# A change to a kernel

A Trainium2 kernel in raw Bass. Each change is traced through the code before it is run; then its result is given, and at the end why.

## The inputs

From the reference program:

~~~python
D_MODEL = 1024
BATCH = 1
SEQ = 256
DEPTH = 1
CHUNK = 128
N_SGU_GROUPS = 8
SGU_WIDTH = D_MODEL
SGU_GROUP_DIM = SGU_WIDTH // N_SGU_GROUPS
N_HEADS = 8
HEAD_DIM = 128
ATTN_WIDTH = N_HEADS * HEAD_DIM
Q_BLOCK = 128
D_FF = -(-8 * D_MODEL // (3 * 256)) * 256
EPS = 1e-6
_IN_SIZES = (SGU_WIDTH, SGU_WIDTH, ATTN_WIDTH, ATTN_WIDTH, ATTN_WIDTH, D_MODEL, D_MODEL, N_HEADS)
IN_WIDTH = sum(_IN_SIZES)
IN_SPLITS = tuple(int(s) for s in np.cumsum(_IN_SIZES)[:-1])
GRID_W = 64
N_MEM = 256
HEAD_DIM_2 = 64
MIX_WIDTH = D_MODEL
POOL_WIDTH = MIX_WIDTH // 4
POOL_WINDOWS = (2, 4, 8, 16)
POOL_GROUP = POOL_WIDTH // len(POOL_WINDOWS)
MLSTM_WIDTH = MIX_WIDTH // 4
MLSTM_HEADS = MLSTM_WIDTH // HEAD_DIM_2
MLSTM_CHUNK = 128
MLSTM_CONV = 5
ATTN_Q_WIDTH = MIX_WIDTH // 2
ATTN_Q_HEADS = ATTN_Q_WIDTH // HEAD_DIM_2
ATTN_KV_HEADS = ATTN_Q_HEADS // 4
ATTN_KV_WIDTH = ATTN_KV_HEADS * HEAD_DIM_2
ROPE_THETA = 10000.0
IN_COLS = sum(IN_SPLITS_2)
CA_HEADS = 4
N_EXPERTS = 16
def setup_inputs(seed=0):
    out = dict(first_inputs(seed))
    for name, value in second_inputs(seed + 1).items():
        if name != "x":
            out[name + "_2"] = value
    return out
def setup_inputs(seed=0):
    import zlib
    import numpy as np
    out = dict(_drawn_inputs(seed))
    spreads = {}
    factors = {'norm_mix_g_2': 2.904,
     'pool_scale_2': 4.181,
     'mlstm_norm_g_2': 6.765,
     'q_norm_g_2': 8.0,
     'k_norm_g_2': 8.0,
     'norm_mem_g_2': 8.0,
     'norm_ffn_g_2': 3.372}
    for name, (base, spread) in spreads.items():
        noise = np.random.default_rng([zlib.crc32(name.encode()), seed]).standard_normal(out[name].shape)
        drawn = base * np.exp(spread * noise) if base else spread * noise
        out[name] = jnp.asarray(drawn.astype(out[name].dtype))
    for name, factor in factors.items():
        out[name] = (out[name] * factor).astype(out[name].dtype)
    return out
~~~

## The kernel

This version passes the check below. Parts that the changes do not touch are left out, as marked.

~~~python
from contextlib import ExitStack
import numpy as np
import concourse.bass as bass
from concourse import mybir
F32 = mybir.dt.float32
F32R = mybir.dt.float32r
ALU = mybir.AluOpType
ACT = mybir.ActivationFunctionType
AX = mybir.AxisListType
P = 128
TOK, D = 256, 1024
TT = TOK // P
KT = D // P
NC = 512
# ... lines 15 to 26 left out
NE, CAP, EFF = 16, 32, 2048
# ... lines 28 to 35 left out
BODY = 2
# ... lines 37 to 92 left out
def build(nc, A, out):
    ctx = ExitStack()
    with ctx:
# ... lines 96 to 98 left out
        def sig(name):
            if name not in sems:
                sems[name] = ctx.enter_context(nc.semaphore(name))
            return sems[name]
# ... lines 103 to 119 left out
        with ExitStack() as parts:
            for region, width, dt in (("ring", SLOTS * SLOT, F32), ("split", 4 * HALF, F32R), ("big", 3 * TT * D, F32R),
# ... lines 122 to 126 left out
                as_f32r[region] = parts.enter_context(nc.sbuf_tensor(f"{region}_r", [P, width], dt))
# ... lines 128 to 133 left out
        round_r, c_pair, m_pair = (as_f32r[region] for region in ("round", "c_pair", "m_pair"))
# ... lines 135 to 156 left out
        def R(name, w=P, parts=P, off=0):
            return round_r[0:parts, RCOL[name] + off:RCOL[name] + off + w]
        ident = C("ident")
# ... lines 160 to 252 left out
        psB = ctx.enter_context(nc.psum_tensor("psB", [P, 4, NC], F32))
# ... lines 254 to 263 left out
        def add(name, parts, halves=None):
# ... lines 265 to 278 left out
        def add_cols(name, w, c0, n=NC, halves=None):
# ... lines 280 to 379 left out
        def _(sp):
            sp.dma_start(ident, A["consts"][:, 0:P]).then_inc(sig("ident_vecs_loaded"), 16)
# ... lines 382 to 407 left out
            def expert_load(n, e=None):
# ... lines 409 to 422 left out
                if s is None:
                    for i, count, dst in SPREAD:
                        c0, c1 = int(i * NC), int((i + count) * NC)
                        sp.dma_start(dst, src[:, c0:c1]).then_inc(expert_signal(n, True), 16)
# ... lines 427 to 441 left out
            sp.wait_ge(*lo_signal(pieces["wo"][-1][0]))
# ... lines 443 to 446 left out
            sp.wait_ge(sig("piece_used"), pieces["wo"][0][0] + 1)
            expert_load(8)
            after_slot(sp, "wo")
# ... lines 450 to 471 left out
        def _(pe):
# ... lines 473 to 546 left out
            def feat_major_wide(ps, name, tag=None):
                for b in range(2):
# ... lines 549 to 555 left out
                    for f in range(2):
# ... lines 557 to 560 left out
                        if tag and b == 0 and f == 0:
                            for i, x_ready in enumerate(("xh_ready", "xl_ready")):
                                for k in range(KT):
                                    pe.wait_ge(sig(x_ready), SPLIT_TURNS.index(tag) * 4 + k // 2 + 1)
                                    pe.matmul(dst[:, i * TOK:(i + 1) * TOK], hi[:, k, fs], HTS[i][:, k, :],
                                              start=(i == 0 and k == 0), stop=False, skip_group_check=True)
                        else:
                            for k in range(KT):
                                pe.matmul(dst, hi[:, k, fs], HTW[:, k, :], start=(k == 0), stop=False, skip_group_check=True)
                        if f == 0:
                            pe.wait_ge(*lo_signal(n))
                        for k in range(KT):
                            ins = pe.matmul(dst[:, 0:TOK], lo[:, k, fs], HTS[0][:, k, :], start=False, stop=(k == KT - 1),
                                            skip_group_check=True)
                    ins.then_inc(sig("piece_used"), 1)
            def keep_warm(spare, n, src=None):
                for _ in range(n):
                    pe.matmul(spare, ident, C("le", spare.shape[1]) if src is None else src, start=True, stop=True)
            def gate_partials(first, n, ps, tag=None):
                for i, x_ready in enumerate(("xh_ready", "xl_ready")):
                    for k in range(KT):
# ... lines 582 to 584 left out
                        ins = pe.matmul(ps[c:c + 32, 0, 0:TOK], GATE_W[:, o:o + 32], HTS[i][:, k, :].bitcast(F32),
                                        start=(i == 0 and k < 4), stop=(i == 1 and k >= 4), skip_group_check=True)
                return ins
            def transposes(tag, src, made=None, tiles=range(KT)):
                for t in range(TT):
# ... lines 590 to 595 left out
                    for k in tiles:
                        ins = pe.transpose(psB[:, k // 2, (k % 2) * TOK + t * P:(k % 2) * TOK + (t + 1) * P],
                                           src[:, t, k * P:(k + 1) * P], ident)
                        if t == TT - 1 and k % 2 == 1:
                            ins.then_inc(sig("turned"), 1)
            def turn_tile(tag, ps, t, x_ready):
                for k in range(KT):
                    pe.wait_ge(sig(x_ready), 2 * t + k // (KT // 2) + 1)
                    ins = pe.transpose(ps[:, k // 2, (k % 2) * TOK + t * P:(k % 2) * TOK + (t + 1) * P],
                                       X[:, t, k * P:(k + 1) * P], ident)
                    if k % 2 == 1 and t == 1:
                        ins.then_inc(sig("turned"), 1)
            def warm_up(n):
                for _ in range(n):
                    pe.matmul(psA[:, 1, 0:TOK], c_pair[:, 0:P], c_pair[:, :], start=True, stop=True)
# ... lines 611 to 613 left out
            pe.transpose(psA[:, 0, 0:NROW], VROWS, C("ident", NROW, NROW)).then_inc(sig("cols_tr"), 1)
# ... lines 615 to 651 left out
            def scores1(grp):
                for b in range(4):
# ... lines 654 to 656 left out
                        pe.wait_ge(sig("consts_rounded"), 1)
                        pe.wait_ge(sig("c_ready"), 1)
                        pe.wait_ge(sig("k_ready"), 1)
                        pe.wait_ge(sig("q_ready"), 1)
                    else:
                        pe.wait_ge(sig("p1_exp"), 4)
                        pe.wait_ge(sig("k_ready"), 2)
                    for t in range(TT):
# ... lines 665 to 672 stand in the diff
                if grp == 1:
                    pe.wait_ge(sig("pt1_ready"), 1)
                    pe.wait_ge(sig("yb_ready"), 1)
                for b in range(4):
                    h = 4 * grp + b
                    for j in range(3):
                        ins = pe.transpose(psB[:, b, j * P:(j + 1) * P], PB[:, h, j * P:(j + 1) * P], ident)
                ins.then_inc(sig("pt1_tr"), 1)
# ... lines 681 to 766 left out
            upper = [(0, 2, le2[:, hi_t]), (1, 2, C("le")), (1, 3, ler2[:, hi_t]), (0, 3, C("le_rev")), (1, 0, ident), (0, 1, C("anti"))]
            both = [(0, 2, le2, slice(0, TOK)), (1, 3, ler2, slice(0, TOK)), (1, 2, C("le"), hi_t), (0, 3, C("le_rev"), hi_t)]
            lower = [(0, 2, le2[:, lo_t]), (1, 3, ler2[:, lo_t]), (0, 0, ident), (1, 1, C("anti"))]
            for i in range(6):
                if i < 4:
                    t, c, m, cs = both[i]
                    pe.matmul(psB[0:8, 2, cs], GPv[:, t, c, :], m, start=(i == 0), stop=(i == 3), skip_group_check=True)
                    t, c, m = lower[i]
                    pe.matmul(psB[32:40, 0, lo_t], GPv[:, t, c, :], m, start=(i == 0), stop=(i == 3), skip_group_check=True)
                t, c, m = upper[i]
                ins = pe.matmul(psB[64:72, 0, hi_t], GPv[:, t, c, :], m, start=(i == 0), stop=(i == 5), skip_group_check=True)
# ... lines 778 to 780 left out
            for t in range(TT):
                ins = pe.transpose(psB[:, 0, t * P:(t + 1) * P], ROWS4[:, t * P:(t + 1) * P], ident)
            ins.then_inc(sig("tk8_tr"), 1)
            tok_major_split(0, "mvo", rows=(1,))
            def ml_products(pair):
# ... lines 786 to 793 left out
                ins.then_inc(sig("ml_mm"), 1)
            def ml_masks(h):
                ps = ML_SPREAD[h % 2]
                if h >= 2:
                    pe.wait_ge(sig("ex_ready"), 2 * (h - 1))
                for d, mask in enumerate(("neg_lt", "neg_gt")):
                    r = M_PAIR[d]
                    sel = R("sel", P, P, (4 * d + h) * P)
# ... lines 802 to 811 stand in the diff
                for d in range(2):
                    base = d * 130
                    a = AM[h % 2][:, d, :]
                    if d == 0:
                        parts = [(0, [(0, 0)]), (1, [(P, 0), (TOK, 1)])]
                    else:
                        parts = [(0, [(0, 0), (P, 1)]), (1, [(TOK, 1)])]
                    for t, terms in parts:
                        for i, (c0, s) in enumerate(terms):
                            ins = pe.matmul(products[:, base + t * 65:base + (t + 1) * 65], a[:, c0:c0 + P],
# ... lines 822 to 838 left out
            for b in range(2):
                for part in range(2):
                    cs = slice(part * TOK, (part + 1) * TOK)
                    for j, x, w, _ in passes("akvup", b, HTS, count=(part == 0)):
                        for t in range(TT):
                            for k in range(h):
                                ins = pe.matmul(psA[:, 2 + part, t * TOK:(t + 1) * TOK], x[:, b * h + k, t * P:(t + 1) * P], w[:, k, cs],
                                                start=(b == 0 and j == 0 and t == 0 and k == 0), stop=(b == 1 and j == 2 and k == h - 1),
                                                skip_group_check=True)
# ... lines 848 to 853 left out
            for i in range(4):
                for t in range(TT):
                    ins = pe.transpose(psB[:, i // 2, (i % 2) * TOK + t * P:(i % 2) * TOK + (t + 1) * P], RQ[:, t, i, :], ident)
# ... lines 857 to 860 left out
            for i in range(2):
                for s in range(TT):
                    for b in range(2):
                        g = 2 * i + b
                        ins = pe.matmul(psA[64 * b:64 * b + 64, 0, i * TOK:(i + 1) * TOK], UP[:, s, g * 64:(g + 1) * 64], band[:, g, s, :],
                                        start=(s == 0), stop=(s == 1), skip_group_check=True)
            ins.then_inc(sig("pool_mm"), 1)
            pe.wait_ge(sig("rope_ready"), 3)
            for t in range(TT):
                ins = pe.transpose(psB[:, 2, t * P:(t + 1) * P], RQ[:, t, 4, :], ident)
# ... lines 871 to 886 left out
            def at_turn(i):
# ... lines 888 to 891 left out
                for g in range(AT_KV):
                    pe.wait_ge(sig("p2_ready"), 2 * i + g + 1)
                    for t in range(TT):
                        for k in range(2):
                            ins = pe.transpose(psB[:, 2 + g, k * TOK + t * P:k * TOK + (t + 1) * P],
                                               P2[:, 2 * (i % 2) + g, t, k * P:(k + 1) * P], ident)
                    ins.then_inc(sig("pt2_tr"), 1)
            def at_values(i):
                pe.wait_ge(sig("pt2_ready"), 2 * i + 2)
                for k in range(2):
                    for g in range(AT_KV):
                        ins = pe.matmul(psB[64 * g:64 * g + 64, 2, 0:TOK], AV[:, k, g * 64:(g + 1) * 64], PT2[:, g, k, :],
                                        start=(k == 0), stop=(k == 1), skip_group_check=True)
# ... lines 905 to 967 left out
            for t in range(TT):
                for i in range(2):
                    ins = pe.transpose(psB[:, 0, i * TOK + t * P:i * TOK + (t + 1) * P], YM[:, t, i * P:(i + 1) * P], ident)
# ... lines 971 to 974 left out
            def turn_last(t, ks):
                for k in ks:
                    ins = pe.transpose(turned_last(t, k // 2)[:, (k % 2) * P:(k % 2 + 1) * P], X[:, t, k * P:(k + 1) * P], ident)
                    if k % 2 == 1:
                        ins.then_inc(sig("turned"), 1)
            def residual_sum(c, t, half):
                sl = slice(half * TOK, (half + 1) * TOK)
                return pe.matmul(psA[:, 2 * c + t, sl], ident, X[:, t, c * NC + sl.start:c * NC + sl.stop], start=(half == 0), stop=(half == 1),
                                 skip_group_check=True)
# ... lines 984 to 996 left out
            def ca_turn(h):
# ... lines 998 to 1000 left out
                for t in range(TT):
                    for k in range(2):
                        ins = pe.transpose(psA[:, 2 + h % 2, k * TOK + t * P:k * TOK + (t + 1) * P],
                                           P3[:, h, t, k * P:(k + 1) * P], ident)
# ... lines 1005 to 1013 left out
            def ca_out(h):
                n = pieces["wo"][h // 2][0]
                w_hi, w_lo = ((W_HI, W_LO)[i][n % 2].rearrange("p (k n) -> p k n", k=2) for i in range(2))
                if h % 2 == 0:
                    if h == 0:
                        assert where["wo"] == used[0]
# ... lines 1020 to 1064 left out
            for k in range(KT):
                wait_h("n5", k, 1)
                j = k % 4
                ins = pe.matmul(psB[32 * j:32 * j + 32, 0, 0:TOK], WR[:, k, :], HT5[:, k, :],
                                start=(k < 4), stop=(k >= 4), skip_group_check=True)
# ... lines 1070 to 1079 left out
            for t in range(TT):
                ins = pe.transpose(psB[0:NE, 1, t * P:(t + 1) * P], AFF[:, t, :], ident)
# ... lines 1082 to 1088 left out
            for t in range(TT):
                ins = pe.transpose(psB[:, 2, t * NE:(t + 1) * NE], TKW[:, t * P:(t + 1) * P], C("ident", NE, NE))
# ... lines 1091 to 1096 left out
            def gather(c0, bank=3, ks=range(KT)):
                for k in ks:
                    for t in range(TT):
                        ins = pe.matmul(psB[:, bank, TOK + k * CAP:TOK + (k + 1) * CAP], XN[:, t, k * P:(k + 1) * P],
                                        SEL[:, t, c0:c0 + CAP] if type(c0) is int else SEL[:, t, bass.ds(c0, CAP)], start=(t == 0), stop=(t == 1))
# ... lines 1102 to 1109 left out
            def expert_pair(e=None):
                for q in range(BODY):
# ... lines 1112 to 1124 left out
                    for k in range(GU_SLOTS):
# ... lines 1126 to 1139 left out
                        if k == 3:
# ... lines 1141 to 1143 left out
                            for t in range(TT):
                                ins = pe.matmul(psB[:, 3, t * P:(t + 1) * P], GSC[:, t, :, :].rearrange("p r n -> p (r n)"),
                                                ident, start=True, stop=True)
# ... lines 1147 to 1161 left out
                    for j in range(DN_SLOTS):
                        if end and 0 < j < DN_SLOTS - 1:
                            keep_warm(psB[:, 3, 0:TOK], j)
                        for c2 in range(2):
# ... lines 1166 to 1169 left out
                            for n in range(2):
                                for r in range(2):
                                    c = 2 * c2 + r
                                    g = 2 * n + r
                                    if w[2 * c + n] is None:
                                        for h in range(2):
                                            ins = pe.matmul(psB[32 * g:32 * g + 32, 2, h * TOK:(h + 1) * TOK],
                                                            HTE[:, c, 32 * j:32 * j + 32], SPREAD[h - 2][2],
                                                            start=False, stop=False, skip_group_check=True)
                                        continue
                                    ins = pe.matmul(psB[32 * g:32 * g + 32, 2, :], HTE[:, c, 32 * j:32 * j + 32], w[2 * c + n],
                                                    start=(j == 0 and c2 == 0), stop=(j == DN_SLOTS - 1 and c2 == 1),
                                                    skip_group_check=True)
                        ins.then_inc(sig("slot_used"), 1)
                    pe.wait_ge(sig("e_dn"), pair_count(e, BODY, q + 1))
                    for n, t in LAST_SUMS:
                        pe.matmul(psA[:, 2 * n + t, :], GC[64 * n:64 * n + 64, t, :], DN[64 * n:64 * n + 64, :],
                                  start=False, stop=True, skip_group_check=True).then_inc(sig("sums"), 1)
# ... lines 1188 to 1192 left out
        def _(act):
# ... lines 1194 to 1200 left out
            def stream_square(x_ready, i, junk):
                t, c0, n = ((0, 0, D), (1, 0, NC), (1, NC, NC))[i]
                act.wait_ge(sig(x_ready), i + 2)
                a.activation(junk[i], X[:, t, c0:c0 + n], ACT.Square, accum_out=SS[:, i:i + 1]).then_inc(sig("squares"), 1)
            def split_hi(name, b=None):
                for n, view in pieces[name] if b is None else pieces[name][b:b + 1]:
                    i = where[name]
                    act.wait_ge(loaded_sem(i), loaded_no(i))
                    if n >= 2:
                        act.wait_ge(sig("piece_used"), n - 1)
                    a.copy(W_HI[n % 2].rearrange("p (k n) -> p k n", k=view.shape[1]), view).then_inc(sig("hi_ready"), 1)
# ... lines 1212 to 1223 left out
            a.activation(junkA[:, 0:1], c_pair[:, 0:1].bitcast(F32), ACT.Square)
# ... lines 1225 to 1230 left out
            split_hi("vs0", 1)
# ... lines 1232 to 1239 left out
            split_hi("vs1")
            act.wait_ge(sig("root_ready"), 1)
            from_pair(0, "vs", VS, ACT.Gelu_apprx_tanh, "vs_gelu")
            split_hi("u0")
# ... lines 1244 to 1246 left out
            a.copy(R("ident"), ident).then_inc(sig("consts_rounded"), 1)
# ... lines 1248 to 1252 left out
            split_hi("u1")
            from_pair(0, "u", YA, ACT.Gelu_apprx_tanh, "u_gelu")
            split_hi("ga0")
            from_pair(1, "u", YA, ACT.Gelu_apprx_tanh, "u_gelu")
            split_hi("ga1")
            from_pair(0, "ga", SG, ACT.Sigmoid, "ga_sig")
            split_hi("q0")
# ... lines 1260 to 1263 left out
            split_hi("q1", 0)
            part_of("q", 0, QT)
            split_hi("q1", 1)
            split_hi("k0", 0)
            part_of("q", 1, QT)
            split_hi("k0", 1)
            split_hi("k1", 0)
            part_of("k", 0, KTt)
            split_hi("k1", 1)
            split_hi("va0", 0)
            part_of("k", 1, KTt)
            split_hi("va0", 1)
# ... lines 1276 to 1288 left out
            split_hi("va1")
            exp1(1)
            split_hi("gb0")
            turned1(0)
            split_hi("gb1")
            act.wait_ge(sig("yag_ready"), 2)
            from_pair(0, "gb", SG, ACT.Sigmoid, "gb_sig")
            split_hi("wout0", 0)
# ... lines 1297 to 1300 left out
            split_hi("wout0", 1)
            operand_hi("mg", banks=(2, 3))
            split_hi("wout1")
# ... lines 1304 to 1310 left out
            split_hi("gu0", 0)
            post_squares(1)
            split_hi("gu0", 1)
# ... lines 1314 to 1323 left out
            for c in range(N_GU):
# ... lines 1325 to 1329 left out
                split_hi(f"gu{c + 1}" if c + 1 < N_GU else "down0", 0)
# ... lines 1331 to 1336 left out
                split_hi(f"gu{c + 1}" if c + 1 < N_GU else "down0", 1)
            for i in range(4, FFT, 4):
                split_hi(f"down{i // 4}")
# ... lines 1340 to 1345 left out
            split_hi("mqk")
# ... lines 1347 to 1365 left out
            split_hi("mvo", 0)
            taps(1)
            split_hi("mvo", 1)
# ... lines 1369 to 1371 left out
            split_hi("aq", 0)
# ... lines 1373 to 1383 left out
            def ml_exp(h):
                ps = ML_SPREAD[h % 2]
                for d in range(2):
                    act.wait_ge(sig("ml_mm"), 5 * (h // 2) + (d + 1, d + 4)[h % 2])
                    if h >= 2:
                        act.wait_ge(sig("am_ready"), 2 * (h - 2) + d + 1)
                    for s in range(TT):
                        c0, n = ((0, TOK), (TOK, P))[s] if d == 0 else ((0, P), (P, TOK))[s]
                        col = (2 * d + s) * 8 + 4 * d + h
                        ins = a.activation(EX[h % 2][:, d, c0:c0 + n], ps[:, d, c0:c0 + n], ACT.Exp, bias=TK8[:, col:col + 1])
# ... lines 1394 to 1396 left out
            split_hi("aq", 1)
            split_hi("akvup", 0)
# ... lines 1399 to 1401 left out
            for t in range(TT):
# ... lines 1403 to 1405 left out
                if t == 0:
                    split_hi("akvup", 1)
            act.wait_ge(sig("mvo_ready"), 1)
            a.activation(OG, OG, ACT.Sigmoid).then_inc(sig("mvo_ready"), 1)
            split_hi("w2b", 0)
# ... lines 1411 to 1449 left out
            split_hi("w2b", 1)
# ... lines 1451 to 1463 left out
            split_hi("wq", 0)
# ... lines 1465 to 1467 left out
            split_hi("wq", 1)
# ... lines 1469 to 1485 left out
            def ca_out(h):
                act.wait_ge(sig("pv3_mm"), h + 1)
                a.copy(OCS[0][:, h, :], psA[:, h % 2, 0:TOK]).then_inc(sig("oc_ready"), 1)
            ca_queries(0)
            ca_queries(1)
            split_hi("wo", 0)
            ca_exp(0)
            ca_queries(2)
# ... lines 1494 to 1506 stand in the diff
            stream_square("x4_ready", 0, SQ5)
            tile_copies("n5", 0, HT5)
            stream_square("x4_ready", 1, SQ5)
            tile_copies("n5", 1, HT5)
            stream_square("x4_ready", 2, SQ5)
            act.wait_ge(sig("lg_ready"), 2)
            for t in range(TT):
                ins = a.activation(AFF[:, t, :], psB[:, 2, t * NE:(t + 1) * NE], ACT.Exp, bias=T_a[:, t:t + 1], scale=RR[:, t:t + 1],
# ... lines 1515 to 1538 left out
        def _(pool):
# ... lines 1540 to 1551 left out
            pool.dma_start(gain[:, 0:D], A["sgu_norm_g"].to_broadcast([P, D])).then_inc(sig("gain_loaded"), 16)
# ... lines 1553 to 1555 left out
            pool.dma_start(gain2, A["mix_post_g"].to_broadcast([P, D])).then_inc(sig("gain_loaded"), 16)
            pool.dma_start(brow, A["rows"].to_broadcast([P, NBROW])).then_inc(sig("small_loaded"), 16)
# ... lines 1558 to 1561 left out
            pool.dma_start(gain[:, 0:D], A["ffn_post_g"].to_broadcast([P, D])).then_inc(sig("gain_loaded"), 16)
# ... lines 1563 to 1568 left out
            def split_lo(name, b=None):
                for n, view in pieces[name] if b is None else pieces[name][b:b + 1]:
                    shape = dict(k=view.shape[1])
                    pool.wait_ge(sig("hi_ready"), n + 1)
                    nc.gpsimd.tensor_tensor(W_LO[n % 2].rearrange("p (k n) -> p k n", **shape), view,
                                            W_HI[n % 2].bitcast(F32).rearrange("p (k n) -> p k n", **shape), ALU.subtract).then_inc(lo_signal(n)[0], 1)
            root("post2")
            root("n3")
            split_lo("mqk")
            pool.wait_ge(sig("aq_gained"), 1)
            pr = QK[:, 1, 0:AT_H, :].rearrange("p h (n two) -> p h n two", two=2)
            cs = [C(nm, 32, P, 32).rearrange("p (a n) -> p a n", a=1).to_broadcast([P, AT_H, 32]) for nm in ("cos", "sin")]
# ... lines 1581 to 1586 left out
            for i in range(2):
                for g in range(AT_KV):
                    o = RQ[:, 1, 0:4, 64 * g:64 * g + 64].rearrange("p i (n two) -> p i n two", two=2)[:, :, :, i]
                    a, b = (turned[2 * i + j][:, 4 * g:4 * g + 4, :] for j in range(2))
                    ins = nc.gpsimd.tensor_tensor(o, a, b, (ALU.subtract, ALU.add)[i])
# ... lines 1592 to 1596 left out
            pool.dma_start(gain[:, 0:D], A["final_norm_g_2"].rearrange("(a n) -> a n", a=1).to_broadcast([P, D])).then_inc(sig("gain_loaded"), 16)
# ... lines 1598 to 1600 left out
        def _(dve):
            v = nc.vector
            chain = [0]
            def link(ins):
                chain[0] += 1
                ins.then_inc(sig("dve_chain"), 1)
                dve.wait_ge(sig("dve_chain"), chain[0])
# ... lines 1608 to 1610 left out
            def norm_rows(tag):
                link(v.tensor_tensor_reduce(XN[:, 1, :], X[:, 1, :], X[:, 1, :], 1.0, 0.0, ALU.mult, ALU.add, SS[:, 1:2]))
                dve.wait_ge(sig("squares"), NORMS.index(tag) + 1)
                root(v.tensor_scalar(VV[:, 0:2], SS[:, 0:2], 1.0 / D, EPS, ALU.mult, ALU.add), tag)
                for t in range(TT):
                    v.tensor_scalar(XN[:, t, :], X[:, t, :], RR[:, t:t + 1], None, ALU.mult).then_inc(sig("rows_normed"), 1)
            def split_lo(name, b=None):
                for n, view in pieces[name] if b is None else pieces[name][b:b + 1]:
                    shape = dict(k=view.shape[1])
                    dve.wait_ge(sig("hi_ready"), n + 1)
                    v.tensor_tensor(W_LO[n % 2].rearrange("p (k n) -> p k n", **shape), view,
                                    W_HI[n % 2].bitcast(F32).rearrange("p (k n) -> p k n", **shape), ALU.subtract).then_inc(sig("lo_ready"), 1)
# ... lines 1623 to 1633 left out
            def post_norm(n, ps, g, halves, loaded, done_name):
# ... lines 1635 to 1640 left out
                link(v.tensor_tensor(VV[:, 0:2], SS[:, 0:2], SS[:, 2:4], ALU.add))
                root(v.tensor_scalar(VV[:, 0:2], VV[:, 0:2], 1.0 / D, EPS, ALU.mult, ALU.add), f"post{n}")
                for t in range(TT):
                    ins = v.scalar_tensor_tensor(X[:, t, :], XN[:, t, :], RR[:, t:t + 1], X[:, t, :], ALU.mult, ALU.add)
                ins.then_inc(sig(done_name), 1)
                dve.wait_ge(sig(done_name), 1)
            v.memset(c_pair[:, :].bitcast(F32), 0.0).then_inc(sig("pair_zeroed"), 1)
# ... lines 1648 to 1657 left out
            split_lo("vs0", 0)
            operand_lo("n1", ROW["mix_pre_g"], banks=(2, 3))
            split_lo("vs0", 1)
            dve.wait_ge(sig("squares"), 1)
            v.tensor_scalar(VV[:, 0:2], SS[:, 0:2], 1.0 / D, EPS, ALU.mult, ALU.add).then_inc(sig("mean_ready"), 1)
            dve.wait_ge(sig("root_ready"), 1)
            for t in range(TT):
                v.tensor_scalar(DG[:, t, :], ident, R1[:, t:t + 1], None, ALU.mult).then_inc(sig("rows_normed"), 1)
            split_lo("vs1")
            dve.wait_ge(sig("consts_loaded"), 16 * 2)
            v.tensor_tensor(WT, WS,
                            C("le").rearrange("p (a t) -> p a t", a=1).to_broadcast([P, H1, P]), ALU.mult).then_inc(sig("wT_ready"), 1)
            split_lo("u0", 0)
            dve.wait_ge(sig("f_mm"), 1)
            v.tensor_copy(FT, psB[:, 0, 0:TOK]).then_inc(sig("f_copied"), 1)
            split_lo("u0", 1)
# ... lines 1674 to 1677 left out
            link(v.tensor_scalar(z, z, bf_col[:, 0:1], None, ALU.add))
# ... lines 1679 to 1687 left out
            root(v.tensor_scalar(VV[:, 0:2], MV[:, :, 1], EPS, None, ALU.add), "ln")
            split_lo("u1", 0)
# ... lines 1690 to 1693 left out
            split_lo("u1", 1)
# ... lines 1695 to 1698 left out
            link(v.tensor_tensor_scan(CN, z, z, 0.0, ALU.add, ALU.max))
            link(v.tensor_copy(c_pair[0:H1, :], CN))
            v.tensor_tensor(c_pair[LO_ROW:PAIR_ROWS, :], CN, c_pair[0:H1, :].bitcast(F32), ALU.subtract).then_inc(sig("c_ready"), 1)
            split_lo("ga0", 0)
            split_lo("ga0", 1)
            for t in range(TT):
                dve.wait_ge(sig("mix_mm"), t + 1)
                dve.wait_ge(sig("u_gelu"), 2)
                for g in range(H1):
                    r = ROW["b_spatial"] + g
                    ya = YA[:, t, g * P:(g + 1) * P]
                    ins = v.scalar_tensor_tensor(ya, psB[:, 2 * t + g // 4, (g % 4) * P:(g % 4 + 1) * P], cols[:, r:r + 1], ya,
                                                 ALU.add, ALU.mult)
                ins.then_inc(sig("ya_mix"), 1)
                split_lo("ga1", t)
            for c in range(2):
# ... lines 1715 to 1718 left out
                split_lo(f"q{c}")
            per_token = RB.rearrange("p (a n) -> p a n", a=1).to_broadcast([P, 4, TOK])
            for c in range(2):
                dve.wait_ge(sig("part_copied"), c + 1)
                q = QT[:, 4 * c:4 * c + 4, :]
                link(v.tensor_tensor(q, q, (psB, psA)[c][:, :, 0:TOK], ALU.add))
                v.scalar_tensor_tensor(q, q, P ** -0.5, per_token, ALU.mult, ALU.mult).then_inc(sig("q_ready"), 1)
                split_lo(f"k{c}")
            def copy_k(c):
                dve.wait_ge(sig("part_copied"), 2 + c + 1)
                keys = KTt[:, 4 * c:4 * c + 4, :]
                link(v.tensor_tensor(keys, keys, (psB, psA)[c][:, :, 0:TOK], ALU.add))
# ... lines 1731 to 1736 stand in the diff
            def copy_va(c):
                after_slot(dve, f"va{c}")
                for t in range(TT):
                    ins = v.tensor_scalar(VA[:, t, c * NC:(c + 1) * NC], psA[:, 2 * c + t, :], R1[:, t:t + 1], None, ALU.mult)
                ins.then_inc(sig("va_ready"), 1)
            def gated(grp):
                dve.wait_ge(sig("pv1_mm"), grp + 1)
                dve.wait_ge(sig("gb_sig"), grp + 1)
# ... lines 1745 to 1752 left out
                v.tensor_tensor(YA[:, :, sl], YA[:, :, sl], SG[:, :, sl], ALU.add).then_inc(sig("yb_ready"), 1)
            copy_k(0)
            split_lo("va0", 0)
            copy_k(1)
            split_lo("va0", 1)
            max1(0)
            split_lo("va1")
            copy_va(0)
            max1(1)
            split_lo("gb0")
# ... lines 1763 to 1765 left out
            split_lo("gb1")
            gated(0)
            split_lo("wout0", 0)
            operand_lo("mg", banks=(0, 1))
            gated(1)
            split_lo("wout0", 1)
            operand_lo("mg", banks=(2, 3))
            split_lo("wout1")
            split_lo("gu0", 0)
            post_norm(1, psA, gain2, ("wout0", "wout1"), 2, "x1_ready")
            norm_rows("n2")
            split_lo("gu0", 1)
            operand_lo("n2", ROW["ffn_pre_g"])
            for c in range(N_GU):
                ps, hid = (psA, psB)[c % 2], SIL[:, c % 2, :, :]
                dve.wait_ge(sig("silu_ready"), 3 * c + 1)
                v.tensor_tensor(hid, hid, ps[:, 0:2, 0:TOK], ALU.add).then_inc(sig("gate_summed"), 1)
                split_lo(f"gu{c + 1}" if c + 1 < N_GU else "down0", 0)
                dve.wait_ge(sig("silu_ready"), 3 * c + 3)
                link(v.tensor_tensor(UPS, UPS, ps[:, 2:4, 0:TOK], ALU.add))
# ... lines 1786 to 1789 left out
                split_lo(f"gu{c + 1}" if c + 1 < N_GU else "down0", 1)
            for i in range(4, FFT, 4):
                split_lo(f"down{i // 4}")
# ... lines 1793 to 1797 left out
            v.tensor_tensor(w, w, g.rearrange("p (k a) -> p k a", a=1).to_broadcast([P, KT, NE]), ALU.mult).then_inc(sig("wr_ready"), 1)
# ... lines 1799 to 1804 left out
            link(v.tensor_tensor(gz, psB[:, 1, 0:32].rearrange("p (t h) -> p t h", t=TT),
                                 gb_bc.rearrange("p (a h) -> p a h", a=1).to_broadcast([P, TT, 16]), ALU.add))
# ... lines 1807 to 1815 left out
            def conv(b):
                dve.wait_ge(sig("first_tap"), b + 1)
                for j in range(1, CONV):
                    for c in (2 * b, 2 * b + 1):
                        r = ROW["mlstm_conv_w_2"] + j * 4 + c
                        ins = v.scalar_tensor_tensor(QM[:, c, :], CQ[:, c, j:j + TOK], cols[:, r:r + 1], QM[:, c, :], ALU.mult, ALU.add)
# ... lines 1822 to 1825 left out
            split_lo("mvo", 0)
# ... lines 1827 to 1837 left out
            split_lo("mvo", 1)
# ... lines 1839 to 1842 left out
            split_lo("aq", 0)
            def ml_decay(h):
                products = ML_PRODUCT[h % 2]
                dve.wait_ge(sig("ml_mm"), 5 * (h // 2) + 3)
                for d in range(2):
# ... lines 1848 to 1854 left out
                    for c0, s0, n in pieces:
                        ins = v.scalar_tensor_tensor(AM[h % 2][:, d, c0:c0 + n], products[:, s0:s0 + n], ML_D ** -0.5,
                                                     EX[h % 2][:, d, c0:c0 + n], ALU.mult, ALU.mult)
# ... lines 1858 to 1863 left out
            split_lo("aq", 1)
# ... lines 1865 to 1868 left out
            split_lo("akvup", 0)
            ml_keep(2)
            ml_keep(3)
            def rope(pr, even, odd, cs, RTv):
                for par, outs in enumerate((even, odd)):
                    v.tensor_tensor(RTv[0], pr[0], cs[par], ALU.mult)
                    link(v.tensor_tensor(RTv[1], pr[1], cs[1 - par], ALU.mult))
                    op = ALU.subtract if par == 0 else ALU.add
                    for o, sel in outs:
                        ins = v.tensor_tensor(o, sel(RTv[0]), sel(RTv[1]), op)
# ... lines 1879 to 1881 left out
            for t in (1, 0):
                if t == 0:
                    dve.wait_ge(sig("q2_squares"), 1)
                v.tensor_tensor(QK[:, t, 0:AT_H, :], psA[:, t, :].rearrange("p (h d) -> p h d", d=AT_D),
                                qg_bc.rearrange("p (a d) -> p a d", a=1).to_broadcast([P, AT_H, AT_D]), ALU.mult).then_inc(sig("aq_gained"), 1)
            split_lo("akvup", 1)
            for t in range(TT):
                dve.wait_ge(sig("q2_squares"), t + 1)
                ins = v.tensor_reduce(VV[:, 10 * t:10 * t + AT_H], RQ[:, t, 0:4, :].rearrange("p i (g d) -> p (i g) d", d=AT_D), AX.X, ALU.add)
            ins.then_inc(sig("aq_ready"), 1)
            dve.wait_ge(sig("aq_ready"), 1)
            v.tensor_scalar(VV_T[:, :, 0:AT_H], VV_T[:, :, 0:AT_H], 1.0 / AT_D, EPS, ALU.mult, ALU.add).then_inc(sig("mean_ready"), 1)
            dve.wait_ge(sig("aq_gained"), 2)
            pr = QK[:, 0, 0:AT_H, :].rearrange("p h (n two) -> p h n two", two=2)
            cs = [C(nm, 32).rearrange("p (a n) -> p a n", a=1).to_broadcast([P, AT_H, 32]) for nm in ("cos", "sin")]
# ... lines 1897 to 1900 left out
            for t in range(TT):
                ins = v.tensor_tensor(KK[:, t, :, :], KK[:, t, :, :],
                                      kg_bc.rearrange("p (a d) -> p a d", a=1).to_broadcast([P, AT_KV, AT_D]), ALU.mult)
# ... lines 1904 to 1907 left out
            for t in range(TT):
                ins = v.tensor_reduce(VV[:, 10 * t + AT_H:10 * t + 10], RQ[:, t, 4, :].rearrange("p (g d) -> p g d", d=AT_D), AX.X, ALU.add)
            link(ins)
            v.tensor_scalar(VV_T[:, :, AT_H:10], VV_T[:, :, AT_H:10], 1.0 / AT_D, EPS, ALU.mult, ALU.add).then_inc(sig("mean_ready"), 1)
            for t in range(TT):
                pr = KK[:, t, :, :].rearrange("p h (n two) -> p h n two", two=2)
                cs = [C(nm, 32, P, 32 * t).rearrange("p (a n) -> p a n", a=1).to_broadcast([P, AT_KV, 32]) for nm in ("cos", "sin")]
# ... lines 1915 to 1920 left out
            for t in range(TT):
                ks = RQ[:, t, 4, :].rearrange("p (h d) -> p h d", d=AT_D)
                ins = v.tensor_tensor(ks, ks, RS[:, 10 * t + 8:10 * t + 10].rearrange("p (h a) -> p h a", a=1).to_broadcast([P, AT_KV, AT_D]), ALU.mult)
# ... lines 1924 to 1943 left out
            def ml_out(step):
# ... lines 1945 to 1954 left out
                elif step == 1:
                    link(v.tensor_tensor(OM16[:, :, 0:64], OM16[:, :, 0:64],
                                         RR[:, 0:16].rearrange("p (a o) -> p a o", o=1).to_broadcast([P, 16, 64]), ALU.mult))
                elif step == 2:
                    for t in range(TT):
                        ins = v.tensor_tensor(YM[:, t, :].rearrange("p (h d) -> p h d", d=64), OM[:, :, 0, t, 0:64], OM[:, :, 1, t, 0:64], ALU.add)
                    link(ins)
                    link(v.tensor_tensor(sq, ey, ey, ALU.mult))
                elif step == 3:
                    link(v.tensor_reduce(MLV[:, 0:8], sq, AX.X, ALU.add))
                    v.tensor_scalar(MLV[:, 0:8], MLV[:, 0:8], 1.0 / ML_D, EPS, ALU.mult, ALU.add).then_inc(sig("mean_ready"), 1)
                elif step == 4:
                    dve.wait_ge(sig("root_ready"), list(ROOTS).index("ml") + 1)
                    link(v.tensor_tensor(ey, ey, RR[:, 0:8].rearrange("p (a o) -> p a o", o=1).to_broadcast([P, 8, 64]), ALU.mult))
                    dve.wait_ge(sig("mvo_ready"), 2)
                    link(v.tensor_tensor(YM, YM, OG, ALU.mult))
                    v.tensor_tensor(YM, YM, mg_bc.rearrange("p (a n) -> p a n", a=1).to_broadcast([P, TT, 256]), ALU.mult).then_inc(sig("ym_ready"), 1)
# ... lines 1972 to 1974 left out
            split_lo("w2b", 0)
            for i in range(AT_H // 2):
                if i == 2:
                    split_lo("w2b", 1)
# ... lines 1979 to 1990 left out
            split_lo("wq", 0)
# ... lines 1992 to 1996 left out
            def residual_mean(tag):
                dve.wait_ge(sig("squares"), 3 + 3 * (tag == "n5") + 3)
                link(v.tensor_tensor(SS[:, 1:2], SS[:, 1:2], SS[:, 2:3], ALU.add))
                v.tensor_scalar(VV[:, 0:2], SS[:, 0:2], 1.0 / D, EPS, ALU.mult, ALU.add).then_inc(sig("mean_ready"), 1)
# ... lines 2001 to 2003 left out
            for t in range(TT):
                for c in range(2):
# ... lines 2006 to 2010 left out
                    v.tensor_tensor(X[:, t, sl], X[:, t, sl], psA[:, 2 * c + t, :], ALU.add).then_inc(sig("x3_ready"), 1)
# ... lines 2012 to 2014 left out
            split_lo("wq", 1)
# ... lines 2016 to 2019 left out
                over_sum("p3", h, h + 1, P3[:, h])
            def ca_rest(h):
                dve.wait_ge(sig("oc_ready"), h + 1)
                v.tensor_tensor(OCS[1][:, h, :], psA[:, h % 2, 0:TOK], OCS[0][:, h, :].bitcast(F32), ALU.subtract).then_inc(sig("ol_ready"), 1)
            ca_max(0)
            ca_norm(0)
            ca_max(1)
            split_lo("wo", 0)
# ... lines 2028 to 2038 stand in the diff
                for c in range(2):
                    if 2 * t + c < 3:
                        dve.wait_ge(sig("tile_mm"), 3 + 2 * t + c + 1)
                    else:
                        after_slot(dve, "wo")
                    sl = slice(c * NC, (c + 1) * NC)
                    v.tensor_tensor(X[:, t, sl], X[:, t, sl], psB[:, 2 * c + t, :], ALU.add).then_inc(sig("x4_ready"), 1)
# ... lines 2046 to 2056 left out
            v.tensor_tensor(AFF, AFF, T_a[:, 4:6].rearrange("p (t a) -> p t a", a=1).to_broadcast([P, TT, NE]), ALU.mult).then_inc(sig("lg_ready"), 1)
# ... lines 2058 to 2071 left out
            def select(t0, t1, e0, e1):
                n = (t1 - t0) * (e1 - e0)
                se = SEL[:, t0:t1, e0 * CAP:e1 * CAP].rearrange("p t (e s) -> p (t e) s", s=CAP)
                return v.tensor_tensor(se, POST[:, t0:t1, e0:e1].rearrange("p t (e a) -> p (t e) a", a=1).to_broadcast([P, n, CAP]),
                                       C("iota", CAP).rearrange("p (a s) -> p a s", a=1).to_broadcast([P, n, CAP]), ALU.is_equal)
            select(0, TT, 0, 1).then_inc(sig("sel_ready"), 1)
            ffn_g = cols[:, ROW["norm_ffn_g_2"]:ROW["norm_ffn_g_2"] + KT].rearrange("p (k a) -> p k a", a=1)
            def next_tokens(count, bank=3, ks=slice(0, KT)):
                dve.wait_ge(sig("e_gathered"), count)
                n = ks.stop - ks.start
                return v.tensor_tensor(XC[:, ks, :], psB[:, bank, TOK + ks.start * CAP:TOK + ks.stop * CAP].rearrange("p (k n) -> p k n", k=n),
                                       ffn_g[:, ks, :].to_broadcast([P, n, CAP]), ALU.mult)
# ... lines 2084 to 2089 left out
            for t in range(TT):
                se = SEL[:, t, 0:NE * CAP].rearrange("p (e s) -> p e s", s=CAP)
                ge = GS[:, t, :].rearrange("p (e s) -> p e s", s=CAP)
                link(v.tensor_tensor(ge, se, AFF[:, t, :].rearrange("p (e a) -> p e a", a=1).to_broadcast([P, NE, CAP]), ALU.mult))
            def expert_pair(e=None):
                for q in range(BODY):
                    c0 = pair_count(e, BODY * CAP, q * CAP)
                    for t in range(TT):
                        gs = GS[:, t, c0:c0 + CAP] if e is None else GS[:, t, bass.ds(c0, CAP)]
                        ins = v.tensor_copy(GSC[:, t, :, :], gs.rearrange("p (a s) -> p a s", a=1).to_broadcast([P, 4, CAP]))
# ... lines 2100 to 2115 left out
            for i, (c, t) in enumerate(LAST_SUMS):
                dve.wait_ge(sig("post_squares"), 8 + i + 1)
                if c == 1:
                    link(v.tensor_tensor(VV[:, t:t + 1], SS[:, i - 1:i], SS[:, i:i + 1], ALU.add))
                    v.tensor_scalar(VV[:, t:t + 1], VV[:, t:t + 1], 1.0 / D, EPS, ALU.mult, ALU.add).then_inc(sig("mean_ready"), 1)
# ... lines 2121 to 2153 left out
~~~

## The check

Each version is built for the chip and then run in the instruction-level simulator with its race detector on. The run must end, and the outputs must be finite and agree with the reference within bounds. A version can fail by a data race, a semaphore race, a deadlock, NaN or inf, wrong values, a read of memory that it has not written, or a refusal by the build. The simulator fills memory that was never written with NaN and refuses most reads of bytes that still belong to an earlier tile.

## Change 1, to the kernel above

~~~diff
--- before.py
+++ after.py
@@ -665,8 +665,7 @@
                         n = (t + 1) * P
                         o = t * P
                         pe.matmul(psB[:, b, o:o + n], QT[:, h, t * P:(t + 1) * P], KTt[:, h, 0:n], start=True, stop=False)
-                        pe.matmul(psB[:, b, o:o + n], R("sel", P, P, h * P), c_pair[:, 0:n], start=False, stop=False)
-                        ins = pe.matmul(psB[:, b, o + t * P:o + n], R("ident"), R("neg_gt"), start=False, stop=True)
+                        ins = pe.matmul(psB[:, b, o:o + n], R("sel", P, P, h * P), c_pair[:, 0:n], start=False, stop=True)
                 ins.then_inc(sig("s1_mm"), 1)
             def turn1(grp):
                 pe.wait_ge(sig("p1_exp"), 8)
@@ -802,10 +801,10 @@
                     o = ps[:, d, :]
                     for s in range(TT):
                         c0, j0, n = ((0, 0, TOK), (TOK, P, P))[s] if d == 0 else ((0, 0, P), (P, 0, TOK))[s]
-                        diag = c0 + s * P - j0
-                        pe.matmul(o[:, c0:c0 + n], sel, r[:, j0:j0 + n], start=True, stop=False)
-                        ins = pe.matmul(o[:, diag:diag + P], R("ident"), R(mask), start=False, stop=True)
-                    ins.then_inc(sig("ml_mm"), 1)
+                        pe.matmul(o[:, c0:c0 + n], sel, r[:, j0:j0 + n], start=True, stop=False, skip_group_check=True)
+                    pe.matmul(o.rearrange("p (a n) -> p a n", n=TOK)[:, :, 0:P], R("ident"),
+                              R(mask).rearrange("p (a n) -> p a n", a=1).to_broadcast([P, 2, P]),
+                              start=False, stop=True, skip_group_check=True).then_inc(sig("ml_mm"), 1)
             def ml_values(h):
                 products = ML_PRODUCT[h % 2]
                 pe.wait_ge(sig("am_ready"), 2 * h + 2)
@@ -1494,13 +1493,13 @@
             ca_exp(1)
             ca_queries(3)
             ca_turned(0)
+            split_hi("wo", 1)
             ca_exp(2)
             ca_turned(1)
             ca_out(0)
             ca_exp(3)
             ca_turned(2)
             ca_out(1)
-            split_hi("wo", 1)
             ca_turned(3)
             ca_out(2)
             ca_out(3)
@@ -1731,6 +1730,11 @@
                 v.tensor_tensor(keys, keys, per_token, ALU.mult).then_inc(sig("k_ready"), 1)
             def max1(grp):
                 dve.wait_ge(sig("s1_mm"), grp + 1)
+                mask = R("neg_gt").bitcast(F32).rearrange("p (a n) -> p a n", a=1).to_broadcast([P, 4, P])
+                for t in range(TT):
+                    diagonal = psB[:, :, 2 * t * P:(2 * t + 1) * P]
+                    ins = v.tensor_tensor(diagonal, diagonal, mask, ALU.add)
+                link(ins)
                 for t in range(TT):
                     ins = v.tensor_reduce(NM[:, 8 * t + 4 * grp:8 * t + 4 * grp + 4], psB[:, :, t * P:t * P + (t + 1) * P], AX.X, ALU.max, negate=True)
                 ins.then_inc(sig("nm1_ready"), 1)
@@ -2028,11 +2032,11 @@
             ca_norm(1)
             ca_max(2)
             ca_max(3)
+            split_lo("wo", 1)
             ca_norm(2)
             ca_rest(0)
             ca_norm(3)
             ca_rest(1)
-            split_lo("wo", 1)
             ca_rest(2)
             ca_rest(3)
             for t in range(TT):
~~~

### Trace

1. The hunks, in diff order.
 - a) `scores1`: the `ident` × `neg_gt` matmul into `psB[:, b, o + t * P:o + n]` is gone. The `sel` matmul now carries `stop=True` and is the `ins` that increments `s1_mm`.
 - b) `ml_masks`: the per-`s` mask matmul is replaced, for each `d`, by one strided matmul over `o` (the row `ps[:, d, :]`), placed after both `s` trips. `ml_mm` is incremented by it.
 - c) ACT: `split_hi("wo", 1)` moves from after `ca_out(1)` to before `ca_exp(2)`. It touches `W_HI`, `hi_ready`, `piece_used`.
 - d) `max1`: two in-place DVE adds on `psB`, a `link`, then the reduces.
 - e) DVE: `split_lo("wo", 1)` moves from after `ca_rest(1)` to before `ca_norm(2)`. It touches `W_LO` and `lo_ready`.

2. Columns of hunks a and d. In `scores1`, t=0 has o=0, n=128, so the removed mask covered 0:128. At t=1, o=128, n=256, and it covered 256:384. The new `diagonal` is `psB[:, :, 2 * t * P:(2 * t + 1) * P]`, that is 0:128 and 256:384. The same blocks are masked in all four banks b, and `max1` then reduces 0:128 and 128:384. The ranges agree.

3. Who orders the new DVE access? `max1` starts with `dve.wait_ge(sig("s1_mm"), grp + 1)`, and PE increments `s1_mm` on its last matmul of the group. Matmuls complete in program order, so every bank is finished. The mask `R("neg_gt")` was read by PE behind `pe.wait_ge(sig("consts_rounded"), 1)`, which precedes `s1_mm`, so its bytes are written before DVE reads them. The reduces already read these bytes of `psB` at the same point, so the adds open no earlier window on PE's side.

4. Do the reduces see the adds? The Trainium skill's vector engine page warns that the DRAIN does not protect a same-engine read after write. The code has `link(ins)` on the t=1 add, which waits on `dve_chain`. The VectorE queue is strict FIFO, so the t=0 add is complete as well. `nm1_ready` comes from the later reduce. The exp's waits are left out; the printed lines do show that `NM` exists only after that increment.

5. Legality of the add: one tensor input in PSUM, one in SBUF, output fp32 in PSUM, shapes [128,4,128] for all three. The mask is bitcast to F32 and broadcast with step 0. The PSUM page of the skill permits one PSUM tensor input and 4-byte writes. For group 1, PE writes again only after `p1_exp` reaches 4, which follows the adds through `nm1_ready` and the exps. No fault is found in a and d.

6. Columns of hunk b. The old `diag = c0 + s * P - j0` gives, for d=0: s=0 → 0; s=1 → 256+128-128 = 256. For d=1: s=0 → 0; s=1 → 128+128-0 = 256. The new output view `o.rearrange("p (a n) -> p a n", n=TOK)[:, :, 0:P]` picks 0:128 and 256:384 if `o` is 512 wide. The definition of `ML_SPREAD` is left out. A 512-wide row of fp32 is exactly one bank, and the moving operand [128,2,128] has 256 columns, so the shapes match. Positions are right.

7. Do the accumulate bits survive until the mask matmul? Take d=0, h=0, in issue order:
 - s=0: `pe.matmul(o[:, 0:256], sel, r[:, 0:256], start=True, stop=False, ...)` clears the bits of the bank, writes 0:256, sets bits 0:256.
 - s=1: `pe.matmul(o[:, 256:384], sel, r[:, 128:256], start=True, ...)` clears the bits of the whole bank again and sets only 256:384. The data in 0:256 stay, with bits now clear.
 - mask: `start=False` on 0:128 and 256:384.

 The skill's PSUM page states that `first_mm` clears `has_written` over the whole 2 KiB bank on the written quadrants, whichever bytes are written, and that a later matmul without it overwrites where the bit is clear. So 256:384 accumulates, while 0:128 is replaced by the bare mask.

8. Can the two `s` trips lie in different banks? A matmul output stays in one bank, and the single mask matmul covers both 0:128 and 256:384 of `o`. Both blocks therefore share the bank. The `skip_group_check=True` arguments silence only the group check. The old order was safe: the s=0 mask was added before the s=1 `start=True`.

9. The case d=1: s=0 writes 0:128 and sets those bits; s=1 writes 128:384 with `start=True`, clearing the bits of 0:128. The mask again overwrites 0:128 and adds on 256:384. The fault therefore recurs for every h and both d, on every schedule, since PE writes land in issue order.

10. Effect. `ml_exp` computes `a.activation(EX[...], ps[:, d, c0:c0 + n], ACT.Exp, bias=TK8[...])`. For s=0 the block 0:128 now holds 0 or the large negative value, without the per-token row `sel`·`r`. The allowed entries become exp(bias) instead of exp(row + bias), and `AM` multiplies by them.

11. Could normalisation hide this? For d=0, token tile 0 has the single term `(0, [(0, 0)])`, so a missing factor per output token scales all 65 product columns alike and may partly cancel in the later division. For d=1, tile 0 is `(0, [(0, 0), (P, 1)])`: the diagonal block lacks the factor and the block from 128 has it. The two are weighted wrongly against each other, and no common scale cancels that. `YM` for the first 128 tokens is wrong, and `mlstm_norm_g_2` is scaled by 6.765, which keeps the mLSTM part large.

12. Is the result finite? exp(bias) without its balancing row could overflow if the cumulated gates are large. The lines that form `TK8` and the gate inputs are not printed, so overflow is possible but not shown. No written-memory or race fault arises: 0:128 was written, and `ml_mm` is still incremented once per `d` by the last matmul, matching `5 * (h // 2) + (d + 1, d + 4)[h % 2]`.

13. Hunk c. For index n of the second wo piece, `act.wait_ge(sig("piece_used"), n - 1)` needs piece n-2, the second wq piece, to be consumed. ACT has already passed `ca_queries(3)`, which needs those products. The wait does not depend on `ca_exp(2)` or any later ACT work. The piece's load line is left out; SP's printed `sp.wait_ge(*lo_signal(pieces["wo"][-1][0]))` depends on the split, not the reverse.

14. Hunk e. DVE waits `hi_ready` ≥ n+1, supplied after ACT's `ca_turned(0)`, which needs `ca_norm(0)`, and `ca_exp(1)`, which needs `ca_max(1)`. Both stand earlier on DVE. There is no cycle, and the orders of `hi_ready` and `lo_ready` stay wo0, wo1. `W_LO[n % 2]` was released by the same `piece_used` value. This closes.

15. Weighing. Hunks a, c, d and e hold on the printed lines. Hunk b loses the first block's accumulate bits to the second `start=True` in the same bank, certain on every run and silent on the chip. The forecast is finite but wrong mLSTM outputs; an overflow in the exp is a lesser possibility.

Verdict before the run: it gives wrong values (chance of passing: 4 in 100).

### Result

The version produced NaN or inf.

~~~text
NonfiniteError: dt.float32@psA_set+1536:[[2048, 128], [1, 128]]_acted has 7262 nonfinite elements, 44.32373046875%
~~~

## Trying a fix

Step 9 found it. In `psA_set+1536:[[2048, 128], [1, 128]]`, 1536 is column 0 of bank 3, likely the `d=1`, `s=0` block read by `ml_exp`; 7262 values are nonfinite because its row is lost. The bank needs one start, on `s == 0`.

~~~diff
--- before.py
+++ after.py
@@ -802,5 +802,5 @@
                     for s in range(TT):
                         c0, j0, n = ((0, 0, TOK), (TOK, P, P))[s] if d == 0 else ((0, 0, P), (P, 0, TOK))[s]
-                        pe.matmul(o[:, c0:c0 + n], sel, r[:, j0:j0 + n], start=True, stop=False, skip_group_check=True)
+                        pe.matmul(o[:, c0:c0 + n], sel, r[:, j0:j0 + n], start=(s == 0), stop=False, skip_group_check=True)
                     pe.matmul(o.rearrange("p (a n) -> p a n", n=TOK)[:, :, 0:P], R("ident"),
                               R(mask).rearrange("p (a n) -> p a n", a=1).to_broadcast([P, 2, P]),
~~~

The `s=0` start clears the whole bank. The `s=1` matmul covers disjoint columns whose bits are clear, so it overwrites them and sets their bits. The mask then adds on 0:128 and 256:384 for both `d`. No count changes. The remaining risk is a fault behind this one: the earlier `split_hi("wo", 1)` and `split_lo("wo", 1)` run later than the reported failure, and they rest partly on left-out lines. A pass is likely. Chance of passing: 88 in 100.

The patched version passed the check.

The pass bears out the cause: with one start per bank, the values are finite and within bounds. It is a cure, and it gives up no part of the change. The moved `wo` splits, the `max1` adds and the strided mask passed together, none tested alone, and the patched version was not run on a chip. That the named block is the `d=1`, `s=0` one stays likely, since the `ML_SPREAD` lines are left out.

## Why change 1 failed

The deciding rule is the zero region on the Trainium skill's PSUM page, measured on trn2: a matmul that starts a group clears the written-bits of its whole 2 KiB bank on the quadrants it writes, and a later one without a start overwrites where the bit is clear. A chip would give wrong numbers without an error. Before the change, each mask matmul ran before the next `start=True`.

The trace in hindsight. Steps 7 to 9 found the cause; the class of failure was missed in step 12: "overflow is possible but not shown". The `TK8` lines are left out, but printed lines point to it. `ml_exp` uses `bias=TK8[:, col:col + 1]`, which the `sel` × `r` term likely balances before the exp. The lists `both`, `upper` and `lower` multiply the gates by `le`, `le_rev` and, across tiles, `le2` and `ler2`, likely to form cumulated rows, and `ROWS4` is transposed just before `tk8_tr`. A sum over 256 tokens needs an average of only about 0.35 per token to pass 88.7, where an fp32 exp overflows.

Step 11 followed normalisation and the error in `YM`, but an inf in `EX` is met before either. Step 15 should have ranked NaN or inf first. The patched version keeps hunks a, c, d and e unchanged and passes, in line with step 15 on them.

To carry over. When the mask matmuls of several column ranges in one PSUM bank are merged and moved after the matmuls that write those ranges, check that no `start=True` on the same bank and quadrants falls between the write of a range and the mask that must add to it. If the lost term balances the bias of an exp, check overflow before forecasting merely wrong values.
